# A change to a kernel

A Trainium2 kernel in Tile for eight cores. Each change is traced through the code before it is run; then its result is given, and at the end why.

## The inputs

From the reference program:

~~~python
D_MODEL = 1024
BATCH = 1
SEQ = 1024
DEPTH = 1
HEAD_DIM = 64
A_HEADS = 4
A_VDIM = 2 * HEAD_DIM
B_HEADS = 8
B_KV_HEADS = 2
B_WINDOW = 128
C_HEADS = 8
C_KV_HEADS = 2
CMP_BLOCK = 32
CMP_STRIDE = 16
CMP_HIDDEN = 256
SEL_BLOCK = 64
N_SELECT = 16
C_WINDOW = 512
MIX_WIDTH = B_HEADS * HEAD_DIM
N_BRANCH = 3
D_FF = 4 * D_MODEL
NUM_BUCKETS = 32
MAX_DISTANCE = 128
TOTAL_HEADS = A_HEADS + B_HEADS + C_HEADS
Q_BLOCK = 128
SEL_Q_BLOCK = 64
NEG_INF = -1e30
FORCE_BONUS = 1e4
EPS = 1e-6
SPLIT_SIZES = (
    A_HEADS * 2 * HEAD_DIM,
    A_HEADS * 2 * HEAD_DIM,
    A_HEADS * A_VDIM,
    B_HEADS * HEAD_DIM,
    B_KV_HEADS * HEAD_DIM,
    B_KV_HEADS * HEAD_DIM,
    C_HEADS * HEAD_DIM,
    6 * C_KV_HEADS * HEAD_DIM,
    C_HEADS * 3,
    N_BRANCH * D_MODEL,
)
IN_COLS = sum(SPLIT_SIZES)
kernel_name = 'hybrid_gated_diffattn_swa_nsa'
_drawn_inputs = setup_float32
def setup_float32(seed: int = 0) -> dict:
    key = jax.random.key(0)
    ks = jax.random.split(key, 17)
    def nrm(k, shape, scale):
        return jax.random.normal(k, shape, jnp.float32) * scale
    return {
        'x': nrm(ks[0], (BATCH, SEQ, D_MODEL), 1.0),
        'w_in': nrm(ks[1], (DEPTH, D_MODEL, IN_COLS), D_MODEL ** -0.5),
        'qk_gain': 1.0 + nrm(ks[2], (DEPTH, 8, HEAD_DIM), 0.1),
        'diff_lambda': nrm(ks[3], (DEPTH, 4, HEAD_DIM), 0.1),
        'diff_subln': 1.0 + nrm(ks[4], (DEPTH, A_VDIM), 0.1),
        'sinks': nrm(ks[5], (DEPTH, B_HEADS), 0.5),
        'cmp_pos': nrm(ks[6], (DEPTH, 2, CMP_BLOCK, HEAD_DIM), 0.5),
        'cmp_w1': nrm(ks[7], (DEPTH, 2, CMP_BLOCK * HEAD_DIM, CMP_HIDDEN), (CMP_BLOCK * HEAD_DIM) ** -0.5),
        'cmp_w2': nrm(ks[8], (DEPTH, 2, CMP_HIDDEN, HEAD_DIM), CMP_HIDDEN ** -0.5),
        'w_branch': nrm(ks[9], (DEPTH, N_BRANCH, MIX_WIDTH, D_MODEL), MIX_WIDTH ** -0.5),
        'w_out': nrm(ks[10], (DEPTH, D_MODEL, D_MODEL), D_MODEL ** -0.5),
        'norm_mix': 1.0 + nrm(ks[11], (DEPTH, D_MODEL), 0.1),
        'norm_mlp': 1.0 + nrm(ks[12], (DEPTH, D_MODEL), 0.1),
        'w_up': nrm(ks[13], (DEPTH, D_MODEL, D_FF), D_MODEL ** -0.5),
        'w_down': nrm(ks[14], (DEPTH, D_FF, D_MODEL), D_FF ** -0.5),
        'rel_bias': nrm(ks[15], (NUM_BUCKETS, TOTAL_HEADS), 0.5),
    }
def setup_float32(seed=0):
    import zlib
    import numpy as np
    out = dict(_drawn_inputs(seed))
    spreads = {}
    factors = {'diff_lambda': 8.0, 'sinks': 8.0}
    for name, (base, spread) in spreads.items():
        noise = np.random.default_rng([zlib.crc32(name.encode()), seed]).standard_normal(out[name].shape)
        drawn = base * np.exp(spread * noise) if base else spread * noise
        out[name] = __import__('jax').numpy.asarray(drawn.astype(out[name].dtype))
    for name, factor in factors.items():
        out[name] = (out[name] * factor).astype(out[name].dtype)
    return out
def setup_inputs():
    return {k: jnp.asarray(v).astype(jnp.bfloat16) for k, v in setup_float32(0).items()}
~~~

## The kernel

This version passes the check below. Parts that the changes do not touch are left out, as marked.

~~~python
import contextlib
import math
import ml_dtypes
import numpy as np
import concourse.bass as bass
import concourse.tile as tile
from concourse import mybir
BF = mybir.dt.bfloat16
F32 = mybir.dt.float32
ALU = mybir.AluOpType
ACT = mybir.ActivationFunctionType
AX = mybir.AxisListType
GROUPS = [list(range(8))]
NEG = -1e30
EPS = 1e-6
LAM_INIT = 0.8 - 0.6 * math.exp(0.0)
SAFE = 60.0
VS, VW, VG, F1 = 384, 449, 514, 518
VA, VB = 0, 129
# ... lines 20 to 57 left out
def kernel(tc, ins, outs):
    nc = tc.nc
    out = outs[0]
    pid = nc.sync.partition_id()
    x = ins["x"][0]
    w_in = ins["w_in"][0].rearrange("(k p) c -> p k c", p=128)
    cdram = nc.inline_tensor(_constants().astype(ml_dtypes.bfloat16), name="consts")
    odram = nc.inline_tensor(_onehot().astype(ml_dtypes.bfloat16), name="onehot")
    gdram = nc.dram_tensor("gband", [40, 384], BF)
    es = contextlib.ExitStack()
    with es:
# ... lines 69 to 74 stand in the diff
        ps_o = es.enter_context(tc.psum_pool(name="ps_o", bufs=2))
        ps_g = es.enter_context(tc.psum_pool(name="ps_g", bufs=2))
        def S():
            return ps_s.tile([128, 1024], F32, name="s", tag="s")
        def T():
            return ps_s.tile([128, 1024], BF, name="t", tag="s")
        def O():
            return ps_o.tile([128, 512], F32, name="o")
        def G():
            return ps_g.tile([128, 512], F32, name="g")
        slots = [wp.tile([128, 4096], BF, name=f"w{i}") for i in range(12)]
        def W(slot):
            return slots[slot]
        def view(t, a, b):
            return t[:, 0:a * b].rearrange("p (a b) -> p a b", b=b)
        recent = []
        hold = None
        def gld(out, in_, free=False):
            d = nc.sync.dma_start(out=out, in_=in_)
            if not free:
                if recent and (len(recent) >= DEPTH or recent[0] is hold):
                    tc.add_manual_dep(d.ins, recent[max(0, len(recent) - DEPTH)].ins.name, mybir.DependencyInfo(mybir.DependencyClass.Sync, mybir.DependencyReason.DATA), reason="short queue")
                recent.append(d)
            return d
        def wload(src, slot, free=False):
            _, a, b = src.shape
            v = view(W(slot), a, b)
            for h in range(2):
                sl = slice(h * a // 2, (h + 1) * a // 2)
                gld(v[:, sl], src[:, sl], free)
            return v
        def cols(c0, n):
            return w_in[:, :, c0:c0 + n]
        xt = big.tile([128, 1024], BF, name="xt")
        zone1 = big.tile([128, 1536], BF, name="zone1")
        zone2 = big.tile([128, 1024], BF, name="zone2")
        ptc = big.tile([64, 1024], BF, name="ptc")
        hT = big.tile([128, 8, 128], BF, name="hT")
        zx = big.tile([128, 1024], F32, name="zx")
        gld(xt[:], x, True)
        gmix = cp.tile([128, 1024], BF, name="gmix")
        gld(gmix[:], ins["norm_mix"][0:1, :].broadcast_to([128, 1024]), True)
        cst = cp.tile([128, 2048], BF, name="cst")
# ... lines 118 to 123 left out
        ident = cst[:, 0:128]
        ones64 = cst[:, 128:256]
        anti = cst[:, 256:384]
        wc = [wload(cols(2304, 512), 0, True)]
# ... lines 128 to 133 stand in the diff
        for s in range(2):
            pb = O()
            nc.tensor.matmul(pb[0:20, 0:384], rb[:], ohm[:, s * 384:(s + 1) * 384], start=True, stop=True)
            nc.vector.tensor_copy(band[:, s, :], pb[0:20, 0:384])
        gld(gdram[:, :].rearrange("(h s) u -> h s u", s=2), band[:], True)
        hank = []
        for nm, row in (("hA", (pid // 2) * 2), ("hB", (pid + 4) * 2 + 1), ("hC", (pid + 12) * 2)):
            t = cp.tile([128, 256], BF, name=nm)
            g0 = gdram[bass.ds(row, 1), 0:256]
# ... lines 143 to 171 stand in the diff
        nc.vector.memset(onet[:], 1.0)
        mhalf = cp.tile([128, 8], F32, name="mhalf")
        nc.vector.memset(mhalf[:], -0.5)
# ... lines 175 to 180 left out
        def rms_T(src, g, late):
            junk = wk.tile([128, 1024], BF, name="junk", tag="h")
# ... lines 183 to 197 left out
        hall = big.tile([128, 8, 8, 128], BF, name="hall")
        with tc.collective(replica_groups=GROUPS, shared_outs=[hall[:]], sems=1) as cc:
            inc = cc.remote_dma_broadcast_einops(hall[:].rearrange("p r k t -> p r (k t)"), hT[:].rearrange("p k t -> p (k t)"), remote_sem=cc.sems[0], repeat="R p f -> S p R f")
            cc.wait_inc(cc.sems[0], inc, acquire=[hall[:]])
# ... lines 202 to 208 left out
        gk = cp.tile([128, 1], F32, name="gk")
# ... lines 210 to 228 left out
            sq = wk.tile([128, 512], F32, name="sq", tag="sq", bufs=3)
# ... lines 230 to 262 left out
        pt = T()
# ... lines 264 to 266 left out
        pt = T()
# ... lines 268 to 270 left out
                nc.tensor.transpose(pt[:, j * 128:(j + 1) * 128], stk[:, a, g, :], ident)
        for a in range(2):
            for g in range(2):
# ... lines 274 to 279 stand in the diff
            cc.wait_inc(cc.sems[0], inc, acquire=[dst1[:]])
        qab = big.tile([128, 1024], BF, name="qab")
        kab = big.tile([128, 1024], BF, name="kab")
        vab = big.tile([128, 8, 194], BF, name="vab")
        for c in (VA + 128, VB + 64):
            nc.gpsimd.memset(vab[:, :, c:c + 1], 1.0)
        vc = cp.tile([64, 65], BF, name="vc")
# ... lines 287 to 327 stand in the diff
                for k in range(8):
                    nc.tensor.matmul(p[:, j * 192:(j + 1) * 192], hall[:, r + j, k, :], wab[:, k, 256:448], start=(k == 0), stop=(k == 7))
            pv = p[:, 0:384].rearrange("p (j c) -> p j c", c=192)
            nc.vector.tensor_copy(vab[:, r:r + 2, VA:VA + 128], pv[:, :, 0:128])
            nc.vector.tensor_copy(vab[:, r:r + 2, VB:VB + 64], pv[:, :, 128:192])
        def gates(n, hf):
            p = G()
            for k in range(8):
                nc.tensor.matmul(p[:], wmg[:, k, n * 128:(n + 1) * 128], hall[:, hf * 4:(hf + 1) * 4, k, :], start=(k == 0), stop=(k == 7))
            th = wk.tile([128, 512], BF, name="th", tag="th")
            nc.scalar.activation(th[:], p[:], ACT.Tanh, scale=0.5)
            nc.vector.tensor_scalar(out=gsrc[:, hf * 4:(hf + 1) * 4, n, :], in0=th[:].rearrange("p (r t) -> p r t", t=128), scalar1=1.0, scalar2=0.5, op0=ALU.add, op1=ALU.mult)
        def compress_in():
# ... lines 341 to 343 left out
            xc = src1[:].rearrange("p s f -> p (s f)")[:, 0:2048].rearrange("p (j n) -> p j n", n=64)
            raw = view(zone2, 16, 64)
            nc.vector.tensor_copy(raw.rearrange("p j (r n) -> p r n j", n=8), dst1[:, :, 256:384].rearrange("p r (n j) -> p r n j", j=16))
            for hf in range(2):
                nc.vector.tensor_tensor(
                    xc[:, hf * 16:(hf + 1) * 16, 0:63], raw[:, :, hf:hf + 63],
                    _bc(posT[:, hf * 16:(hf + 1) * 16].unsqueeze(2), [128, 16, 63]), ALU.add)
            return xc
        def compress(xc):
            u = wk.tile([128, 4, 64], F32, name="gu", tag="kn0", bufs=1)
            sp = S()
            pos_ = [sp[:, 0:512], sp[:, 512:1024]]
            for hf in range(2):
                for jj in range(32):
                    for a in range(2):
                        nc.tensor.matmul(pos_[a][:, hf * 64:hf * 64 + 63], cw1[jj // 16][a * 64:(a + 1) * 64, jj % 16, hf * 128:(hf + 1) * 128],
                                         xc[a * 64:(a + 1) * 64, jj, 0:63], start=(jj == 0), stop=(jj == 31))
            for a in range(2):
                nc.vector.tensor_copy(u[:, 2 * a:2 * a + 2, 0:63], pos_[a][:, 0:128].rearrange("p (h n) -> p h n", n=64)[:, :, 0:63])
            uv = u[:, :, 0:63]
            u2 = wk.tile([128, 4, 64], F32, name="gu2", tag="kn1", bufs=2)
            u3 = wk.tile([128, 4, 64], F32, name="gu3", tag="kn1", bufs=2)
            gel = wk.tile([128, 4, 64], BF, name="gel", bufs=1)
            nc.vector.tensor_tensor(u2[:, :, 0:63], uv, uv, ALU.mult)
            nc.vector.tensor_scalar(out=u2[:, :, 0:63], in0=u2[:, :, 0:63], scalar1=0.044715, scalar2=1.0, op0=ALU.mult, op1=ALU.add)
            nc.vector.tensor_tensor(u3[:, :, 0:63], u2[:, :, 0:63], uv, ALU.mult)
            nc.vector.tensor_scalar(out=u3[:, :, 0:63], in0=u3[:, :, 0:63], scalar1=-2.0 * math.sqrt(2.0 / math.pi), scalar2=80.0, op0=ALU.mult, op1=ALU.min)
# ... lines 371 to 375 left out
        def compress_out(gel):
# ... lines 377 to 389 left out
            kcn = wk.tile([64, 64], BF, name="kcn", bufs=1)
            nc.vector.scalar_tensor_tensor(out=kcn[0:63, :], in0=kcv[0:63, 0:64], scalar=krs[0:63, :], in1=gcomb[0:63, 2, :], op0=ALU.mult, op1=ALU.mult)
            return kcn
        def compress_key(kcn):
            pt = T()
            nc.tensor.transpose(pt[0:64, 0:63], kcn[0:63, :], ident[0:63, 0:63])
            nc.vector.tensor_copy(kcT[:, 0:63], pt[0:64, 0:63])
        def qT(kind, a, b):
            if kind in "AB":
                r = 0 if kind == "A" else 64
                return qab[r:r + 64, a * 128:b * 128]
            r = 0 if kind == "S" else 64
            return dst1[r:r + 64, a:b, 0:128]
        def kT(kind, a, b):
            if kind in "AB":
                r = 0 if kind == "A" else 64
                return kab[r:r + 64, a * 128:b * 128]
            r = 0 if kind == "S" else 64
            return dst1[r:r + 64, a:b, 128:256]
        def vV(kind, kb, v0, dv):
            return (vab if kind in "AB" else dst1)[:, kb, v0:v0 + dv]
        def load_wb():
# ... lines 412 to 434 stand in the diff
                cc.wait_inc(cc.sems[0], inc, acquire=[dst])
        gd = src1[:].rearrange("p s f -> p (s f)")[:, 0:3072].rearrange("p (r n t) -> p r n t", r=8, n=3)
        def send_ab():
# ... lines 438 to 501 stand in the diff
                nc.vector.tensor_scalar_mul(src2[:, i, 0:128], po[:, 0:128], rs[:, 0:1])
# ... lines 503 to 512 stand in the diff
                nc.vector.reciprocal(rs[:], rs[:])
                nc.vector.tensor_tensor(rs[:], rs[:], dst1[:, i, VG:VG + 3], ALU.mult)
                acc = wk.tile([128, 64], F32, name="acc")
                nc.vector.tensor_scalar_mul(acc[:], po[:, 0:64], rs[:, 0:1])
                nc.vector.scalar_tensor_tensor(out=acc[:], in0=po[:, 65:129], scalar=rs[:, 1:2], in1=acc[:], op0=ALU.mult, op1=ALU.add)
                nc.vector.scalar_tensor_tensor(out=src2c[:, i, :], in0=po[:, 130:194], scalar=rs[:, 2:3], in1=acc[:], op0=ALU.mult, op1=ALU.add)
            def compressed():
                sp = S()
                for h in range(2):
                    nc.tensor.matmul(sp[0:63, h * 512:(h + 1) * 512], kcT[:, 0:63], dst1[0:64, h * 4:(h + 1) * 4, 0:128], start=True, stop=True, skip_group_check=True)
                nc.scalar.activation(ptc[0:63, :], sp[0:63, :], ACT.Exp)
# ... lines 524 to 591 stand in the diff
                q = qT(kind, i, i + 1)
                mm = []
                for b0 in range(lo, i + 1, 4):
                    b1 = min(b0 + 4, i + 1)
                    c0 = (b0 - lo) * 128
# ... lines 597 to 611 left out
            def softmax_pv(sp, nk, vfn, dv, extra_max=None):
                nm = sm.tile([128, 1], F32, name="nm")
# ... lines 614 to 620 stand in the diff
                nb = (nk + 127) // 128
# ... lines 622 to 629 stand in the diff
                for b in range(nb):
                    nc.tensor.matmul(po[:, 0:dv], pT[0:w, b * 128:(b + 1) * 128], vfn(b), start=(b == 0), stop=(b == nb - 1))
# ... lines 632 to 634 left out
            for i in range(8):
                sp, nk = scores(i, "A", 0, hA, False)
                po, rs, _ = softmax_pv(sp, nk, lambda b: vab[:, b, VA:VA + 128], 128)
# ... lines 638 to 643 left out
                es_ = sm.tile([128, 1], F32, name="es")
# ... lines 645 to 663 left out
                po, rs, _ = softmax_pv(sp, nk, lambda b: dst1[:, b, VS:VS + 64], 64)
# ... lines 665 to 668 left out
                lo = max(0, i - 4)
                sp, nk = scores(i, "W", lo, hC, i >= 4)
                po, rs, _ = softmax_pv(sp, nk, lambda b: dst1[:, lo + b, VW:VW + 64], 64)
                ri = sm.tile([128, 1], F32, name="ri")
                nc.vector.reciprocal(ri[:], rs[:])
# ... lines 674 to 719 stand in the diff
                for j in range(2):
                    for n in range(2):
                        o_ = p[:, (j * 2 + n) * 128:(j * 2 + n + 1) * 128]
                        for k in range(4):
                            nc.tensor.matmul(o_, wb[n][:, k, (r + j) * 128:(r + j + 1) * 128], mixT[:, n * 4 + k, :], start=(k == 0), stop=(k == 3))
                t = wk.tile([128, 2, 2, 128], F32, name="yt", tag="sq", bufs=3)
                nc.vector.tensor_tensor(t[:], p[:].rearrange("p (j n t) -> p j n t", j=2, n=2), gd[:, r:r + 2, 0:2, :], ALU.mult)
                nc.vector.tensor_tensor(yacc[:, r:r + 2, :], t[:, :, 0], t[:, :, 1], ALU.add)
            load_wu(7)
            load_wd(0)
            mc = nc.scalar.copy(mix[:, 8:12].rearrange("p a (b d) -> p (a b) d", d=64), dst2c[:])
            turn_mix(2, nc.vector.tensor_copy)
            yT = view(zone2, 8, 128)
            for r in range(0, 8, 4):
                p = O()
                for j in range(4):
                    for k in range(4):
                        nc.tensor.matmul(p[:, j * 128:(j + 1) * 128], wb[2][:, k, (r + j) * 128:(r + j + 1) * 128], mixT[:, 8 + k, :], start=(k == 0), stop=(k == 3))
                t = wk.tile([128, 4, 128], F32, name="yt", tag="sq", bufs=3)
                nc.vector.tensor_tensor(t[:], p[:].rearrange("p (j t) -> p j t", j=4), gd[:, r:r + 4, 2, :], ALU.mult)
                nc.vector.tensor_tensor(yT[:, r:r + 4, :], t[:], yacc[:, r:r + 4, :], ALU.add)
            load_wd(1)
            for i in range(4, 7):
                load_wu(i)
            x2 = zx
            p = S()
            for hf in range(2):
                for k in range(8):
                    nc.tensor.matmul(p[:, hf * 512:(hf + 1) * 512], yT[:, k, :], wo[hf][:, k, :], start=(k == 0), stop=(k == 7))
                c = slice(hf * 512, (hf + 1) * 512)
                nc.vector.tensor_tensor(x2[:, c], p[:, c], xt[:, c], ALU.add)
            load_wd(2)
            load_wd(3)
            rms_T(x2[:], gmlp[:], True)
            aT = hall[:].rearrange("p r k t -> p (r k) t")[:, 0:32]
            for i in range(8):
                p = (O, G)[i % 2]()
                for j in range(4):
                    for k in range(8):
# ... lines 759 to 764 left out
            for qt in range(4):
                c = slice(qt * 256, (qt + 1) * 256)
                pf = (O, G)[qt % 2]()
                for k in range(32):
# ... lines 769 to 775 stand in the diff
                nc.sync.dma_start(out=out[0].rearrange("(r p) f -> p r f", p=128)[:, :, c], in_=ev)
~~~

## The check

Each version is built for the chip and then run in the instruction-level simulator with its race detector on. The run must end, and the outputs must be finite and agree with the reference within bounds. A version can fail by a data race, a semaphore race, a deadlock, NaN or inf, wrong values, a read of memory that it has not written, or a refusal by the build. The simulator fills memory that was never written with NaN and refuses most reads of bytes that still belong to an earlier tile. Tile gives a tile its slot at its first write; tiles of one tag take their slots in the order in which the code first writes them, while other ready work may be reordered; a deadlock over slots is found when the kernel is built.

## Change 1, to the kernel above

~~~diff
--- before.py
+++ after.py
@@ -69,6 +69,7 @@
         cp = es.enter_context(tc.sbuf_pool(name="const", bufs=1))
         wp = es.enter_context(tc.sbuf_pool(name="weights", bufs=1))
         big = es.enter_context(tc.sbuf_pool(name="big", bufs=1))
+        rp = es.enter_context(tc.sbuf_pool(name="ring", bufs=5))
         wk = es.enter_context(tc.sbuf_pool(name="work", bufs=2))
         sm = es.enter_context(tc.sbuf_pool(name="small", bufs=4))
         ps_s = es.enter_context(tc.psum_pool(name="ps_s", bufs=2))
@@ -128,6 +129,21 @@
         wc.append(wload(cols(2816, 512), 1, True))
         gains = cp.tile([128, 8, 64], BF, name="gains")
         gld(gains[:], ins["qk_gain"][0:1].broadcast_to([128, 8, 64]), True)
+        prm = cp.tile([1, 648], BF, name="prm")
+        gld(prm[:, 0:640], ins["rel_bias"][:, :].rearrange("a b -> (a b)").unsqueeze(0), True)
+        gld(prm[:, 640:648], ins["sinks"][0:1, :], True)
+        sink = cp.tile([128, 1], BF, name="sink")
+        gld(sink[:], ins["sinks"][0:1, bass.ds(pid, 1)].broadcast_to([128, 1]), True)
+        cpos = cp.tile([32, 2, 64], BF, name="cpos")
+        gld(cpos[:], ins["cmp_pos"][0].rearrange("a b c -> b a c"), True)
+        cw2 = cp.tile([128, 2, 2, 64], BF, name="cw2")
+        gld(cw2[:], ins["cmp_w2"][0].rearrange("a (k p) d -> p a k d", p=128), True)
+        dlam = cp.tile([128, 4, 64], BF, name="dlam")
+        subln = cp.tile([128, 128], BF, name="subln")
+        gmlp = cp.tile([128, 1024], BF, name="gmlp")
+        gld(dlam[:], ins["diff_lambda"][0:1].broadcast_to([128, 4, 64]), True)
+        gld(subln[:], ins["diff_subln"][0:1].broadcast_to([128, 128]), True)
+        gld(gmlp[:], ins["norm_mlp"][0:1].broadcast_to([128, 1024]), True)
         wc.append(wload(cols(3328, 280), 2, True))
         nc.scalar.preload_act_table_set("natural_log_exp_and_others")
         band = cp.tile([20, 2, 384], BF, name="band")
@@ -143,29 +159,19 @@
             gld(t[:], bass.AP(g0.tensor, g0.offset, [[1, 128], [1, 256]]), True)
             hank.append(t)
         hA, hB, hC = hank
-        prm = cp.tile([1, 648], BF, name="prm")
-        gld(prm[:, 0:640], ins["rel_bias"][:, :].rearrange("a b -> (a b)").unsqueeze(0), True)
-        gld(prm[:, 640:648], ins["sinks"][0:1, :], True)
         wab = view(W(3), 8, 448)
         for o, c0, n in ((0, pid * 64, 64), (64, pid * 64 + 1536, 64), (128, pid * 64 + 512, 64),
                          (192, (pid // 4) * 64 + 2048, 64), (256, (pid // 2) * 128 + 1024, 128), (384, (pid // 4) * 64 + 2176, 64)):
             gld(wab[:, :, o:o + n], w_in[:, :, bass.ds(c0, n)])
         wmg = view(W(6), 8, 384)
-        for n in range(3):
-            gld(wmg[:, :, n * 128:(n + 1) * 128], w_in[:, :, bass.ds(pid * 128 + (3608 + n * 1024), 128)])
-        gld(cst[:, 384:2048], cdram[:, 384:2048], True)
-        cpos = cp.tile([32, 2, 64], BF, name="cpos")
-        gld(cpos[:], ins["cmp_pos"][0].rearrange("a b c -> b a c"), True)
-        cw2 = cp.tile([128, 2, 2, 64], BF, name="cw2")
-        gld(cw2[:], ins["cmp_w2"][0].rearrange("a (k p) d -> p a k d", p=128), True)
-        sink = cp.tile([128, 1], BF, name="sink")
-        gld(sink[:], ins["sinks"][0:1, bass.ds(pid, 1)].broadcast_to([128, 1]), True)
-        cw1 = []
-        for hv in range(2):
-            t = view(W(4 + hv), 16, 256)
-            for a in range(2):
-                gld(t[a * 64:(a + 1) * 64], ins["cmp_w1"][0, a, hv * 1024:(hv + 1) * 1024].rearrange("(j d) h -> d j h", d=64))
-            cw1.append(t)
+        cw1 = [view(W(4 + hv), 16, 256) for hv in range(2)]
+        def load_mid():
+            for n in range(3):
+                gld(wmg[:, :, n * 128:(n + 1) * 128], w_in[:, :, bass.ds(pid * 128 + (3608 + n * 1024), 128)])
+            gld(cst[:, 384:2048], cdram[:, 384:2048], True)
+            for hv in range(2):
+                for a in range(2):
+                    gld(cw1[hv][a * 64:(a + 1) * 64], ins["cmp_w1"][0, a, hv * 1024:(hv + 1) * 1024].rearrange("(j d) h -> d j h", d=64))
         epst = cp.tile([128, 1], F32, name="epst")
         nc.vector.memset(epst[:], EPS)
         onet = cp.tile([128, 1], F32, name="onet")
@@ -274,6 +280,25 @@
                 j = a * 2 + g
                 e = nc.vector.tensor_copy if g else nc.scalar.copy
                 e(src1[:, g * 4:(g + 1) * 4, 128 + a * 128:256 + a * 128], _bc(pt[:, j * 128:(j + 1) * 128].unsqueeze(1), [128, 4, 128]))
+        ebt = [cp.tile([128, 256], BF, name="eb" + nm) for nm in "ABC"]
+        eA, eB, eC = ebt
+        for eb, hk in zip(ebt, hank):
+            pb = O()
+            nc.tensor.matmul(pb[:, 0:256], anti, hk[:], start=True, stop=True)
+            nc.scalar.activation(eb[:], pb[:, 0:256], ACT.Exp)
+        nlam = cp.tile([128, 1], F32, name="nlam")
+        lt = wk.tile([128, 2, 64], F32, name="lt", bufs=1)
+        lv = dlam[:].rearrange("p (a b) d -> p a b d", b=2)
+        nc.vector.tensor_tensor(lt[:], lv[:, :, 0, :], lv[:, :, 1, :], ALU.mult)
+        ls = sm.tile([128, 2], F32, name="ls")
+        nc.vector.tensor_reduce(ls[:], lt[:], AX.X, ALU.add)
+        nc.scalar.activation(ls[:], ls[:], ACT.Exp)
+        nc.vector.tensor_tensor(nlam[:], ls[:, 1:2], ls[:, 0:1], ALU.subtract)
+        nc.vector.tensor_scalar_add(nlam[:], nlam[:], -LAM_INIT)
+        esk = cp.tile([128, 5], F32, name="esk")
+        nc.vector.memset(esk[:], 0.0)
+        nc.vector.memset(esk[:, 2:3], 1e-35)
+        nc.scalar.activation(esk[:, 1:2], sink[:], ACT.Exp)
         dst1 = big.tile([128, 8, F1], BF, name="dst1")
         with tc.collective(replica_groups=GROUPS, shared_outs=[dst1[:]], sems=1) as cc:
             inc = cc.remote_dma_broadcast_einops(dst1[:], src1[:], remote_sem=cc.sems[0], rearrange="R p S f -> S p R f")
@@ -287,41 +312,40 @@
         nc.vector.memset(vc[:], 1.0)
         kcT = cp.tile([64, 64], BF, name="kcT")
         posT = cp.tile([128, 32], BF, name="posT")
-        ebt = [cp.tile([128, 256], BF, name="eb" + nm) for nm in "ABC"]
-        eA, eB, eC = ebt
         src2 = big.tile([128, 8, 192], BF, name="src2")
         src2c = big.tile([128, 8, 64], BF, name="src2c")
         dst2 = big.tile([128, 8, 192], BF, name="dst2")
         dst2c = big.tile([128, 8, 64], BF, name="dst2c")
         gsrc = big.tile([128, 8, 3, 128], BF, name="gsrc")
-        dlam = cp.tile([128, 4, 64], BF, name="dlam")
-        subln = cp.tile([128, 128], BF, name="subln")
-        gmlp = cp.tile([128, 1024], BF, name="gmlp")
-        nlam = cp.tile([128, 1], F32, name="nlam")
         mixt = big.tile([128, 12, 128], BF, name="mixt")
-        arena = [W(7 + i) for i in range(4)]
-        def bands():
-            for eb, hk in zip(ebt, hank):
-                pb = O()
-                nc.tensor.matmul(pb[:, 0:256], anti, hk[:], start=True, stop=True)
-                nc.scalar.activation(eb[:], pb[:, 0:256], ACT.Exp)
-        def project_t(tt, hf):
-            dst = (qab, kab)[tt]
-            c = slice(hf * 512, (hf + 1) * 512)
-            p = G()
-            for k in range(8):
-                nc.tensor.matmul(p[:], wab[:, k, tt * 128:(tt + 1) * 128], hall[:, hf * 4:(hf + 1) * 4, k, :], start=(k == 0), stop=(k == 7))
-            sq = wk.tile([128, 512], BF, name="sqt", tag="th")
-            nc.scalar.activation(sq[:], p[:], ACT.Square)
-            ms = O()
-            nc.tensor.matmul(ms[:], ones64, sq[:], start=True, stop=True)
-            rt = wk.tile([128, 512], F32, name="rt", tag="sq", bufs=3)
-            nc.scalar.activation(rt[:], ms[:], ACT.Ln, bias=epst[:])
-            nc.scalar.activation(rt[:], rt[:], ACT.Exp, scale=-0.5)
-            if tt == 0:
-                nc.vector.tensor_tensor(dst[:, c], p[:], rt[:], ALU.mult)
-            else:
-                nc.vector.scalar_tensor_tensor(out=dst[:, c], in0=p[:], scalar=gk[:], in1=rt[:], op0=ALU.mult, op1=ALU.mult)
+        def project_qk(fill):
+            p = [S(), S()]
+            def main(tt, hf):
+                for k in range(8):
+                    nc.tensor.matmul(p[tt][:, hf * 512:(hf + 1) * 512], wab[:, k, tt * 128:(tt + 1) * 128], hall[:, hf * 4:(hf + 1) * 4, k, :], start=(k == 0), stop=(k == 7))
+            def norm(tt, hf):
+                c = slice(hf * 512, (hf + 1) * 512)
+                dst = (qab, kab)[tt]
+                sq = wk.tile([128, 512], BF, name="sqt", tag="th")
+                nc.scalar.activation(sq[:], p[tt][:, c], ACT.Square)
+                ms = O()
+                nc.tensor.matmul(ms[:], ones64, sq[:], start=True, stop=True)
+                rt = wk.tile([128, 512], F32, name="rt", tag="sq", bufs=3)
+                nc.scalar.activation(rt[:], ms[:], ACT.Ln, bias=epst[:])
+                nc.scalar.activation(rt[:], rt[:], ACT.Exp, scale=-0.5)
+                if tt == 0:
+                    nc.vector.tensor_tensor(dst[:, c], p[tt][:, c], rt[:], ALU.mult)
+                else:
+                    nc.vector.scalar_tensor_tensor(out=dst[:, c], in0=p[tt][:, c], scalar=gk[:], in1=rt[:], op0=ALU.mult, op1=ALU.mult)
+            main(0, 0)
+            main(1, 0)
+            norm(0, 0)
+            main(0, 1)
+            norm(1, 0)
+            main(1, 1)
+            norm(0, 1)
+            fill()
+            norm(1, 1)
         def project_v(r):
             p = G()
             for j in range(2):
@@ -412,23 +436,13 @@
             return [wload(ins["w_branch"][0, n].rearrange("(k p) c -> p k c", p=128), (11, 0, 1)[n]) for n in range(3)]
         def load_wo(i):
             return wload(ins["w_out"][0].rearrange("(k p) c -> p k c", p=128)[:, :, i * 512:(i + 1) * 512], 2 + i)
+        SU = (7, 8, 9, 10, 4, 5, 6, 11)
+        SD = (0, 1, 2, 3, 7, 8, 9, 10)
         def load_wu(i):
-            return wload(ins["w_up"][0].rearrange("(k p) c -> p k c", p=128)[:, :, i * 512:(i + 1) * 512], 4 + i)
+            return wload(ins["w_up"][0].rearrange("(k p) c -> p k c", p=128)[:, :, i * 512:(i + 1) * 512], SU[i])
         def load_wd(i):
             hf, k = divmod(i, 4)
-            return wload(ins["w_down"][0][k * 1024:(k + 1) * 1024, hf * 512:(hf + 1) * 512].rearrange("(k p) c -> p k c", p=128), i)
-        def small():
-            gld(dlam[:], ins["diff_lambda"][0:1].broadcast_to([128, 4, 64]), True)
-            gld(subln[:], ins["diff_subln"][0:1].broadcast_to([128, 128]), True)
-            gld(gmlp[:], ins["norm_mlp"][0:1].broadcast_to([128, 1024]), True)
-            lt = wk.tile([128, 2, 64], F32, name="lt", bufs=1)
-            lv = dlam[:].rearrange("p (a b) d -> p a b d", b=2)
-            nc.vector.tensor_tensor(lt[:], lv[:, :, 0, :], lv[:, :, 1, :], ALU.mult)
-            ls = sm.tile([128, 2], F32, name="ls")
-            nc.vector.tensor_reduce(ls[:], lt[:], AX.X, ALU.add)
-            nc.scalar.activation(ls[:], ls[:], ACT.Exp)
-            nc.vector.tensor_tensor(nlam[:], ls[:, 1:2], ls[:, 0:1], ALU.subtract)
-            nc.vector.tensor_scalar_add(nlam[:], nlam[:], -LAM_INIT)
+            return wload(ins["w_down"][0][k * 1024:(k + 1) * 1024, hf * 512:(hf + 1) * 512].rearrange("(k p) c -> p k c", p=128), SD[i])
         def exchange(dst, src):
             with tc.collective(replica_groups=GROUPS, shared_outs=[dst], sems=1) as cc:
                 inc = cc.remote_dma_broadcast_einops(dst, src, remote_sem=cc.sems[0], rearrange="R p S f -> S p R f")
@@ -438,64 +452,89 @@
             exchange(dst2[:], src2[:])
         def send_gates():
             exchange(gd.rearrange("p r n t -> p r (n t)"), gsrc[:].rearrange("p r n t -> p r (n t)"))
+        mix = view(zone1, 12, 128)
+        mixT = mixt
+        def turn_mix(q, e):
+            pt = T()
+            for j in range(4):
+                nc.tensor.transpose(pt[:, j * 128:(j + 1) * 128], mix[:, q * 4 + j, :], ident)
+            e(mixT[:, q * 4:(q + 1) * 4].rearrange("p a b -> p (a b)"), pt[:, 0:512])
+        def mix_ab():
+            nc.scalar.copy(mix[:, 4:8].rearrange("p a (b d) -> p (a b) d", d=64), dst2[:, :, 128:192])
+            turn_mix(1, nc.vector.tensor_copy)
+            oa = wk.tile([128, 4, 128], F32, name="oa", tag="sq", bufs=3)
+            d2 = dst2[:].rearrange("p (h c) f -> p h c f", c=2)
+            nc.vector.scalar_tensor_tensor(out=oa[:], in0=d2[:, :, 1, 0:128], scalar=nlam[:], in1=d2[:, :, 0, 0:128], op0=ALU.mult, op1=ALU.add)
+            osq = wk.tile([128, 4, 128], F32, name="osq", tag="sq", bufs=3)
+            nc.scalar.activation(osq[:], oa[:], ACT.Square)
+            oss = sm.tile([128, 4], F32, name="oss")
+            nc.vector.tensor_reduce(oss[:], osq[:], AX.X, ALU.add)
+            nc.vector.tensor_scalar(out=oss[:], in0=oss[:], scalar1=1.0 / 128, scalar2=EPS, op0=ALU.mult, op1=ALU.add)
+            ors = sm.tile([128, 4], F32, name="ors")
+            nc.gpsimd.tensor_tensor(ors[:], oss[:], mhalf[:, 0:4], ALU.pow)
+            nc.vector.tensor_scalar_mul(ors[:], ors[:], 1.0 - LAM_INIT)
+            for h in range(4):
+                nc.vector.scalar_tensor_tensor(out=mix[:, h, :], in0=oa[:, h, :], scalar=ors[:, h:h + 1], in1=subln[:], op0=ALU.mult, op1=ALU.mult)
+            turn_mix(0, nc.scalar.copy)
         def attend_plain():
-            esk = sm.tile([128, 5], F32, name="esk")
-            nc.vector.memset(esk[:], 0.0)
-            nc.vector.memset(esk[:, 2:3], 1e-35)
-            nc.scalar.activation(esk[:, 1:2], sink[:], ACT.Exp)
-            kinds = {"A": (0, eA, 8), "B": (64, eB, 2), "S": (0, eC, 8), "W": (64, eC, 5)}
+            spans = {"A": (0, eA, 8), "B": (64, eB, 2), "S": (0, eC, 8), "W": (64, eC, 5)}
+            def blocks(kind, order):
+                return [(kind, i, kb) for i in order for kb in range(i, max(-1, i - spans[kind][2]), -1)]
+            def tiles(x, y):
+                x, y, made = list(x), list(y), []
+                while x or y:
+                    lo = [(b, c * 128) for c, b in enumerate(x[:4])]
+                    x = x[4:]
+                    src = y or x
+                    hi = [(b, 512 + c * 128) for c, b in enumerate(src[:4])]
+                    del src[:4]
+                    made.append((lo, hi))
+                return made
             where = {}
-            def step(j, segs):
+            def step(lohi):
+                lo, hi = lohi
                 sp = S()
-                off = 0
-                mm = []
-                band = []
-                for kind, kb in segs:
-                    row, eb, span = kinds[kind]
-                    n = min(8, kb + span) - kb
-                    for q in range(n):
-                        where[kind, kb, kb + q] = (j, off + q * 128)
-                    band.append((off, min(n, 2) * 128, eb[:, 0:min(n, 2) * 128]))
-                    if kind == "W" and n == 5:
-                        band.append((off + 512, 128, cst[:, 512:640]))
-                    o = off
-                    while o < off + n * 128:
-                        e = min(off + n * 128, (o // 512 + 1) * 512)
-                        qa = kb + (o - off) // 128
-                        qe = kb + (e - off) // 128
-                        mm.append((sp[:, o:e], kT(kind, kb, kb + 1), qT(kind, qa, qe)))
-                        o = e
-                    off += n * 128
-                def post():
-                    a = next(a for a in range(4) if room[a] >= off)
-                    pt = arena[a][:, 4096 - room[a]:4096 - room[a] + off]
-                    room[a] -= off
-                    nc.scalar.activation(pt, sp[:, 0:off], ACT.Exp)
-                    for o, n, eb in band:
-                        nc.vector.tensor_tensor(pt[:, o:o + n], pt[:, o:o + n], eb, ALU.mult)
-                    pts[j] = pt
-                return mm, post
-            def run(steps):
-                made = [step(j, segs) for j, segs in steps]
+                pt = rp.tile([128, 1024], BF, name="pt")
+                at = {}
                 for x in range(4):
-                    for mm, _ in made:
-                        if x < len(mm):
-                            o_, l_, r_ = mm[x]
-                            nc.tensor.matmul(o_, l_, r_, start=True, stop=True, skip_group_check=True)
-                for _, post in made:
-                    post()
-            pts = {}
-            room = [4096] * 4
-            count = [0]
-            def go(*grp):
-                run([(count[0] + x, segs) for x, segs in enumerate(grp)])
-                count[0] += len(grp)
+                    for part in lohi:
+                        if x < len(part):
+                            (kind, i, kb), c = part[x]
+                            nc.tensor.matmul(sp[:, c:c + 128], kT(kind, kb, kb + 1), qT(kind, i, i + 1), start=True, stop=True, skip_group_check=True)
+                            where[kind, i, kb] = (pt, c)
+                            at[c] = (kind, i, kb)
+                nlo, nhi = len(lo) * 128, len(hi) * 128
+                if nlo == 512 or not nhi:
+                    spans_ = [(0, nlo + nhi)]
+                else:
+                    spans_ = [(0, nlo), (512, 512 + nhi)]
+                for a, b in spans_:
+                    if b > a:
+                        nc.scalar.activation(pt[:, a:b], sp[:, a:b], ACT.Exp)
+                done = set()
+                for c in sorted(at):
+                    kind, i, kb = at[c]
+                    if c in done:
+                        continue
+                    eb = spans[kind][1]
+                    if kb == i:
+                        n = 2 if at.get(c + 128) == (kind, i, i - 1) else 1
+                        nc.vector.tensor_tensor(pt[:, c:c + n * 128], pt[:, c:c + n * 128], eb[:, 0:n * 128], ALU.mult)
+                        if n == 2:
+                            done.add(c + 128)
+                    elif kb == i - 1:
+                        nc.vector.tensor_tensor(pt[:, c:c + 128], pt[:, c:c + 128], eb[:, 128:256], ALU.mult)
+                    elif kind == "W" and kb == i - 4:
+                        nc.vector.tensor_tensor(pt[:, c:c + 128], pt[:, c:c + 128], cst[:, 512:640], ALU.mult)
+            def weighted(po, kind, i, c0, v, v0, dv):
+                lo = max(0, i + 1 - spans[kind][2])
+                for kb in range(i, lo - 1, -1):
+                    pt, c = where[kind, i, kb]
+                    nc.tensor.matmul(po[:, c0:c0 + dv], pt[:, c:c + 128], v[:, kb, v0:v0 + dv], start=(kb == i), stop=(kb == lo), skip_group_check=True)
             def finish_ab(i):
                 po = O()
-                for kind, lo, c0, v0, dv in (("A", 0, 0, VA, 129), ("B", max(0, i - 1), 129, VB, 65)):
-                    for kb in range(lo, i + 1):
-                        j, c = where[kind, kb, i]
-                        nc.tensor.matmul(po[:, c0:c0 + dv], pts[j][:, c:c + 128], vab[:, kb, v0:v0 + dv], start=(kb == lo), stop=(kb == i), skip_group_check=True)
+                weighted(po, "A", i, 0, vab, VA, 129)
+                weighted(po, "B", i, 129, vab, VB, 65)
                 rs = sm.tile([128, 2], F32, name="rs2")
                 nc.vector.tensor_tensor(rs[:], po[:, 128:194:65], esk[:, 0:2], ALU.add)
                 nc.vector.reciprocal(rs[:], rs[:])
@@ -503,10 +542,8 @@
                 nc.vector.tensor_scalar_mul(src2[:, i, 128:192], po[:, 129:193], rs[:, 1:2])
             def finish_c(i):
                 po = O()
-                for kind, lo, c0, v0 in (("S", 0, 65, VS), ("W", max(0, i - 4), 130, VW)):
-                    for kb in range(lo, i + 1):
-                        j, c = where[kind, kb, i]
-                        nc.tensor.matmul(po[:, c0:c0 + 65], pts[j][:, c:c + 128], dst1[:, kb, v0:v0 + 65], start=(kb == lo), stop=(kb == i), skip_group_check=True)
+                weighted(po, "S", i, 65, dst1, VS, 65)
+                weighted(po, "W", i, 130, dst1, VW, 65)
                 nc.tensor.matmul(po[:, 0:65], ptc[0:63, i * 128:(i + 1) * 128], vc[0:63, :], start=True, stop=True, skip_group_check=True)
                 rs = sm.tile([128, 3], F32, name="rs3")
                 nc.vector.tensor_tensor(rs[:], po[:, 64:195:65], esk[:, 2:5], ALU.add)
@@ -524,68 +561,79 @@
                 nc.vector.tensor_tensor(ptc[0:63, :], ptc[0:63, :], cst[0:63, 1024:2048], ALU.mult)
             load_wb()
             load_wo(0)
-            project_v(0)
-            go([("A", 0)], [("B", 0)])
-            project_v(2)
-            go([("A", 1)], [("B", 1)])
+            for i in range(4):
+                load_wu(i)
+            project_qk(lambda: (project_v(0), project_v(2)))
+            ab = tiles(blocks("A", range(8)), blocks("B", range(8)))
+            cc_ = tiles(blocks("S", range(7, -1, -1)), blocks("W", range(7, -1, -1)))
+            step(ab[0])
             project_v(4)
-            go([("A", 2)], [("B", 2)])
+            step(ab[1])
             project_v(6)
             load_wo(1)
             finish_ab(0)
             finish_ab(1)
-            go([("A", 3)], [("B", 3)])
+            step(ab[2])
             xc = compress_in()
             finish_ab(2)
+            gates(0, 0)
+            step(ab[3])
+            gel = compress(xc)
+            load_wu(4)
+            load_wu(5)
             finish_ab(3)
-            go([("A", 4), ("A", 5)], [("B", 4), ("B", 5)])
-            gel = compress(xc)
-            load_wu(0)
-            load_wu(1)
-            go([("A", 6), ("A", 7)], [("B", 6), ("B", 7)])
+            step(ab[4])
+            gates(0, 1)
             finish_ab(4)
+            step(ab[5])
+            kcn = compress_out(gel)
+            gates(1, 0)
             finish_ab(5)
-            gates(0, 0)
+            step(ab[6])
+            compress_key(kcn)
+            gates(1, 1)
             finish_ab(6)
+            step(cc_[0])
             finish_ab(7)
             send_ab()
-            load_wu(3)
-            go([("S", 0)], [("W", 0)])
-            kcn = compress_out(gel)
-            gates(0, 1)
-            go([("S", 1)], [("W", 1)])
-            compress_key(kcn)
-            gates(1, 0)
-            go([("S", 2)], [("W", 2)])
             compressed()
-            gates(1, 1)
-            go([("S", 3)], [("W", 3)])
-            finish_c(0)
-            finish_c(1)
             gates(2, 0)
-            go([("S", 4), ("S", 5)], [("W", 4), ("W", 5)])
-            finish_c(2)
-            finish_c(3)
+            step(cc_[1])
             gates(2, 1)
             send_gates()
-            load_wu(2)
-            go([("S", 6), ("S", 7)], [("W", 6), ("W", 7)])
-            for i in range(4, 8):
+            load_wu(6)
+            step(cc_[2])
+            finish_c(7)
+            step(cc_[3])
+            step(cc_[4])
+            finish_c(6)
+            step(cc_[5])
+            step(cc_[6])
+            finish_c(5)
+            mix_ab()
+            step(cc_[7])
+            finish_c(4)
+            step(cc_[8])
+            for i in range(3, -1, -1):
                 finish_c(i)
         def attend_max():
             turn = [0]
+            ring = rp.tile([128, 4096], BF, name="ring", bufs=1)
             load_wb()
             load_wo(0)
+            for i in range(4):
+                load_wu(i)
+            project_qk(lambda: None)
             for r in range(0, 8, 2):
                 project_v(r)
             load_wo(1)
             compress_key(compress_out(compress(compress_in())))
-            load_wu(0)
-            load_wu(1)
+            load_wu(4)
+            load_wu(5)
             for n in range(3):
                 for hf in range(2):
                     gates(n, hf)
-            load_wu(2)
+            load_wu(6)
             def scores(i, kind, lo, hk, far_mask):
                 nk = (i + 1 - lo) * 128
                 sp = S()
@@ -614,7 +662,7 @@
                 nc.vector.tensor_reduce(nm[:], sp[:, 0:nk], AX.X, ALU.max, negate=True)
                 if extra_max is not None:
                     nc.vector.tensor_tensor(nm[:], nm[:], extra_max, ALU.min)
-                pr = arena[0][:, turn[0] * 1024:(turn[0] + 1) * 1024]
+                pr = ring[:, turn[0] * 1024:(turn[0] + 1) * 1024]
                 rs = sm.tile([128, 1], F32, name="rsum")
                 nc.scalar.activation(pr[:, 0:nk], sp[:, 0:nk], ACT.Exp, bias=nm[:], accum_out=rs[:])
                 pt = T()
@@ -622,8 +670,8 @@
                 for b in range(nb):
                     w = min(128, nk - b * 128)
                     nc.tensor.transpose(pt[0:w, b * 128:(b + 1) * 128], pr[:, b * 128:b * 128 + w], ident)
-                pT = arena[1][:, turn[0] * 1024:(turn[0] + 1) * 1024]
-                turn[0] = (turn[0] + 1) % 4
+                pT = ring[:, 2048 + turn[0] * 1024:3072 + turn[0] * 1024]
+                turn[0] = (turn[0] + 1) % 2
                 w = min(128, nk)
                 nc.vector.tensor_copy(pT[0:w, 0:nb * 128], pt[0:w, 0:nb * 128])
                 po = O()
@@ -674,46 +722,19 @@
                 nc.vector.tensor_tensor(ri[:], ri[:], gt[:, 2:3], ALU.mult)
                 nc.vector.scalar_tensor_tensor(out=src2c[:, i, :], in0=po[:, 0:64], scalar=ri[:], in1=acc[:], op0=ALU.mult, op1=ALU.add)
             send_ab()
-            load_wu(3)
             send_gates()
+            mix_ab()
         eng = [mybir.EngineType.PE, mybir.EngineType.Activation, mybir.EngineType.DVE, mybir.EngineType.SP, mybir.EngineType.Pool]
         val = {e: nc.values_load(flag[:, 0:1], engines=[e], min_val=0, max_val=1) for e in eng}
         for arm in tc.Switch(val, 2):
             recent.clear()
-            bands()
-            small()
-            for tt in range(2):
-                for hf in range(2):
-                    project_t(tt, hf)
+            load_mid()
             (attend_max if arm == 0 else attend_plain)()
             exchange(dst2c[:], src2c[:])
             wb = [view(W(i), 4, 1024) for i in (11, 0, 1)]
             wo = [view(W(2 + i), 8, 512) for i in range(2)]
-            wu = [view(W(4 + i), 8, 512) for i in range(8)]
-            wd = [view(W(i), 8, 512) for i in range(8)]
-            mix = view(zone1, 12, 128)
-            mixT = mixt
-            def turn_mix(q, e):
-                pt = T()
-                for j in range(4):
-                    nc.tensor.transpose(pt[:, j * 128:(j + 1) * 128], mix[:, q * 4 + j, :], ident)
-                e(mixT[:, q * 4:(q + 1) * 4].rearrange("p a b -> p (a b)"), pt[:, 0:512])
-            nc.scalar.copy(mix[:, 4:8].rearrange("p a (b d) -> p (a b) d", d=64), dst2[:, :, 128:192])
-            turn_mix(1, nc.vector.tensor_copy)
-            oa = wk.tile([128, 4, 128], F32, name="oa", tag="sq", bufs=3)
-            d2 = dst2[:].rearrange("p (h c) f -> p h c f", c=2)
-            nc.vector.scalar_tensor_tensor(out=oa[:], in0=d2[:, :, 1, 0:128], scalar=nlam[:], in1=d2[:, :, 0, 0:128], op0=ALU.mult, op1=ALU.add)
-            osq = wk.tile([128, 4, 128], F32, name="osq", tag="sq", bufs=3)
-            nc.scalar.activation(osq[:], oa[:], ACT.Square)
-            oss = sm.tile([128, 4], F32, name="oss")
-            nc.vector.tensor_reduce(oss[:], osq[:], AX.X, ALU.add)
-            nc.vector.tensor_scalar(out=oss[:], in0=oss[:], scalar1=1.0 / 128, scalar2=EPS, op0=ALU.mult, op1=ALU.add)
-            ors = sm.tile([128, 4], F32, name="ors")
-            nc.gpsimd.tensor_tensor(ors[:], oss[:], mhalf[:, 0:4], ALU.pow)
-            nc.vector.tensor_scalar_mul(ors[:], ors[:], 1.0 - LAM_INIT)
-            for h in range(4):
-                nc.vector.scalar_tensor_tensor(out=mix[:, h, :], in0=oa[:, h, :], scalar=ors[:, h:h + 1], in1=subln[:], op0=ALU.mult, op1=ALU.mult)
-            turn_mix(0, nc.scalar.copy)
+            wu = [view(W(i), 8, 512) for i in SU]
+            wd = [view(W(i), 8, 512) for i in SD]
             yacc = view(zx, 8, 128)
             for r in range(0, 8, 2):
                 p = O()
@@ -769,7 +790,7 @@
                     nc.tensor.matmul(pf[:, 0:256], aT[:, k, :], wd[qt // 2 * 4 + k // 8][:, k % 8, qt % 2 * 256:qt % 2 * 256 + 256], start=(k == 0), stop=(k == 31))
                 fin = zone1[:, qt * 256:(qt + 1) * 256]
                 nc.vector.tensor_tensor(fin, pf[:, 0:256], x2[:, c], ALU.add)
-                ev = view(W(8 + qt // 2), 16, 256)[:, qt % 2 * 8:qt % 2 * 8 + 8]
+                ev = view(W(4 + qt // 2), 16, 256)[:, qt % 2 * 8:qt % 2 * 8 + 8]
                 with tc.collective(replica_groups=GROUPS, shared_outs=[ev], sems=1) as cc:
                     inc = cc.remote_dma_broadcast_einops(ev, fin, remote_sem=cc.sems[0], repeat="R p f -> S p R f")
                     cc.wait_inc(cc.sems[0], inc, acquire=[ev])
~~~

### Trace

1. Hunks in order.
 - A pool `rp` named "ring" with `bufs=5` is opened in SBUF beside `cp`, `wp`, `big`, `wk` and `sm`.
 - Loads of `prm`, `sink`, `cpos`, `cw2`, `dlam`, `subln` and `gmlp` move earlier.
 - Loads of `wmg`, `cst[:, 384:2048]` and `cw1` move into `load_mid()`, called in each arm.
 - The `eb` bands, `nlam` and `esk` move ahead of the first exchange; `esk` moves from `sm` to `cp`.
 - `project_t` becomes `project_qk`, holding both `S()` tiles.
 - `arena` goes. `SU` and `SD` renumber the weight slots.
 - `mix_ab` moves into the arms.
 - `attend_plain` packs 128x128 blocks into `pt` tiles from `rp`; `attend_max` takes `ring` [128, 4096] from `rp`.
 - `ev` moves from slots 8, 9 to 4, 5.

2. Block lists. A has 1+2+...+8 = 36 blocks, B 15, S 36, W 1+2+3+4+5*4 = 30. For ab, tiles 0-2 take four A and four B, tile 3 takes A12-15 and B12-14, tiles 4 and 5 take A16-23 and A24-31, and tile 6 takes A32-35 with an empty `hi`. That is seven, matching `ab[0]`..`ab[6]`. For cc, tiles 0-6 are full, tile 7 has S28-31 and W28-29, tile 8 has S32-35: nine, matching `cc_[8]`. Each partial `hi` has `nlo == 512`, so the exponential covers (0,896), (0,768) or (0,512), exactly the written columns.

3. Can five `pt` slots deadlock? Tile ab5 can take ab0's slot, whose last reader is `finish_ab(2)` (A3, B3), issued before it. ab6 can take ab1's, last read by `finish_ab(4)` (B7), before it. cc0 can take ab2's, last read by `finish_ab(6)` (B11), before it. cc1 can take ab3's, last read by `finish_ab(7)` (B13, B14), before it. cc2, cc3 and cc4 can take those of ab4, ab5 and ab6, all read by then. cc5 can take cc0's, read by `finish_c(7)`; cc6 can take cc1's, last read by `finish_c(6)` (W5-7); cc7 can take cc2's, last read by `finish_c(5)` (W10, W11); cc8 can take cc3's, last read by `finish_c(4)` (W15). Every release precedes its reuse in code order, so no slot cycle exists.

4. Is every block made before it is consumed? `finish_ab(3)` needs A6-9 and B5-6, in ab1 and ab2. `finish_ab(7)` needs A28-35 in ab5 and ab6. `finish_c(5)` needs S15-20 and W10-14, in cc2 to cc5, all stepped. `finish_c(0)` needs S35 in cc8 and W29 in cc7. The `where` lookups all succeed.

5. PSUM. The pools use 4 + 2 + 2 = 8 banks. In a step, B or W rows 64-127 write bank 1 while A or S rows 0-63 write bank 0, so the Trainium skill's PSUM warning about different row tiles in one bank is respected. In ab4 and ab5 both halves use rows 0-63. Each score group is one start-and-stop matmul. In `finish_ab`, the A group stops before B's start clears the bank's bits, so no open partial sum is lost. `project_qk` gives each half its own bank, and `fill` uses `G()` only, so the held `S()` pair blocks nothing.

6. Masks. `eb[:, 0:128]` meets `kb == i`, `eb[:, 128:256]` meets `kb == i - 1`, and `cst[:, 512:640]` meets `kb == i - 4` for W. These are the offsets the old `step` used for q = kb, kb+1 and kb+4. A diagonal pair split over two tiles takes the `n = 1` and `elif` paths.

7. Weight slots. wu0-3 go to 7-10, free once `arena` is gone. wu4 and wu5 go to 4 and 5 after `compress(xc)`, the last reader of `cw1`. wu6 goes to 6 after the last `gates`. wu7 goes to 11 after the `wb[0]` loop. The unchanged `for i in range(4, 7): load_wu(i)` loads the same bytes again before use. wd4-7 would fall on wu0-3's slots; the lines that issue them are left out. `ev` on slots 4, 5 sits on wu4 and wu5, as it did before on 8, 9.

8. Moved tiles and `mix_ab`. `prm`, `sink`, `dlam` and `cpos` are loaded before their readers. `anti` lies in `cst[:, 256:384]`, outside the moved load. `mix_ab` reads `dst2` after the exchange that acquires it, in both arms, and the exchange order ab, gates, c is the same in both. In `attend_max`, `pr` uses ring columns 0-2047 and `pT` 2048-4095, with `turn` modulo 2; Tile orders that reuse.

9. Does the new pool fit? Growth: `pt` 5 x 2048 = 10240, `ring` 8192, together 18432 bytes per partition, with two tags and nothing given back, since `arena` was only a list of weight slots.
 - Weights: 12 x 8192 = 98304.
 - `big`, printed: xt 2048, zone1 3072, zone2 2048, ptc 2048, hT 2048, zx 4096, hall 16384, dst1 8288, qab 2048, kab 2048, vab 3104, src2 3072, src2c 1024, dst2 3072, dst2c 1024, gsrc 6144, mixt 3072: 64640.
 - `cp`, printed: gmix 2048, cst 4096, gains 1024, prm 1296, band 1536, three hankels 1536, three eb 1536, cpos 256, cw2 512, dlam 512, subln 256, gmlp 2048, about 390 of small ones: about 17040.
 - `wk`: junk 2 x 2048, sq 3 x 2048, th 2 x 1024, kn0 1024, kn1 2048, gel 512, kcn 128, lt 512, acc 512: 17024.

10. The old sum is about 197000 bytes without `src1`, whose allocation is left out; its exchange into `dst1` implies 8288 more, so about 205300. The Trainium skill's SBUF page gives 224 KiB active, about 208 KiB (212992 bytes) usable after the descriptor scratch. The old kernel fits. The new sum is about 215400 without `src1` and 223700 with it. Both exceed 212992, and the second by over 10 KiB, before `rb`, `gcomb` and other unprinted tiles. The pools stay open together in `es`, so no region is handed back. The sum would fit only if the whole 224 KiB (229376) were available.

11. Weighing. Schedule, slots, masks, banks and weight renumbering all close. The one fault is space: `rp` adds 18 KiB to a kernel whose printed tiles leave under 8 KiB. It would be met at build, before any run. The remaining doubt is how much scratch this build reserves. The forecast is a refusal for lack of SBUF space.

Verdict before the run: the build refuses it (chance of passing: 35 in 100).

### Result

The version was refused by the build.

~~~text
ValueError: Not enough space for pool "work" with 18.46875 kb per partition, max_allocated=0 in MemoryType.SB. There was 4.375 kb per partition left
Pool allocated at kernel.py:92
~~~

## Trying a fix

Step 9 found it: the 18 KiB pool `rp` precedes `wk`, so "work" asks for 18.46875 kb with 4.375 kb left, 14.09375 short, and "small" still follows. Only dropping the whole pool recovers enough; one weight slot, `W(10)`, holds four score tiles, and `wu3` loads later.

~~~diff
--- before.py
+++ after.py
@@ -70,5 +70,4 @@
         wp = es.enter_context(tc.sbuf_pool(name="weights", bufs=1))
         big = es.enter_context(tc.sbuf_pool(name="big", bufs=1))
-        rp = es.enter_context(tc.sbuf_pool(name="ring", bufs=5))
         wk = es.enter_context(tc.sbuf_pool(name="work", bufs=2))
         sm = es.enter_context(tc.sbuf_pool(name="small", bufs=4))
@@ -492,8 +491,10 @@
                 return made
             where = {}
+            turn = [0]
             def step(lohi):
                 lo, hi = lohi
                 sp = S()
-                pt = rp.tile([128, 1024], BF, name="pt")
+                pt = W(10)[:, turn[0] * 1024:(turn[0] + 1) * 1024]
+                turn[0] = (turn[0] + 1) % 4
                 at = {}
                 for x in range(4):
@@ -562,5 +563,5 @@
             load_wb()
             load_wo(0)
-            for i in range(4):
+            for i in range(3):
                 load_wu(i)
             project_qk(lambda: (project_v(0), project_v(2)))
@@ -590,10 +591,10 @@
             gates(1, 0)
             finish_ab(5)
-            step(ab[6])
             compress_key(kcn)
             gates(1, 1)
             finish_ab(6)
+            step(ab[6])
+            finish_ab(7)
             step(cc_[0])
-            finish_ab(7)
             send_ab()
             compressed()
@@ -609,9 +610,9 @@
             finish_c(6)
             step(cc_[5])
+            finish_c(5)
             step(cc_[6])
-            finish_c(5)
             mix_ab()
+            finish_c(4)
             step(cc_[7])
-            finish_c(4)
             step(cc_[8])
             for i in range(3, -1, -1):
@@ -619,8 +620,8 @@
         def attend_max():
             turn = [0]
-            ring = rp.tile([128, 4096], BF, name="ring", bufs=1)
+            ring = W(10)
             load_wb()
             load_wo(0)
-            for i in range(4):
+            for i in range(3):
                 load_wu(i)
             project_qk(lambda: None)
@@ -761,6 +762,5 @@
                 nc.vector.tensor_tensor(yT[:, r:r + 4, :], t[:], yacc[:, r:r + 4, :], ALU.add)
             load_wd(1)
-            for i in range(4, 7):
-                load_wu(i)
+            load_wu(3)
             x2 = zx
             p = S()
~~~

Without `rp`, 22.375 kb stand before "work", leaving 3.90625 kb for "small", about what the passing kernel had. Four regions need each last reader before the overwrite: `finish_ab(6)` now precedes `ab[6]`, `finish_ab(7)` precedes `cc_[0]`, `finish_c(5)` precedes `cc_[6]`, and `finish_c(4)` precedes `cc_[7]`. `load_wu(3)` replaces reloads of `wu4` to `wu6`. The risk lies in faults that the build refusal hid, such as register-addressed loads inside the arms. Chance of passing: 77 in 100.

The patched version passed the check.

The pass confirms that dropping `rp` cures the shortage; the patched version was not run on a chip. The patch gives up the fifth `pt` region and the early load of `wu3`, and moves score steps behind finishes. "Only dropping the whole pool recovers enough" is not shown: a 2 KiB remnant would leave 20.375 kb before "work", which is enough for it, and 1.90625 kb for "small", whose size no message gives. No run tested the reordering or the dropped reloads alone.

## Why change 1 failed

A pool holds the sum over its tags of `bufs` times the padded bytes of the tag's largest tile while it stays open, and pools open together must fit side by side; the builder's message applies that rule. Before the change the attention scratch lay in `arena`, views of slots 7 to 10 that `wp` had already counted. `load_wu(3)` followed the A and B work on slot 7, and `load_wu(i)` for 4 to 6 came after attention.

On a chip. The build refuses this version, so no program exists and nothing reaches a chip.

The trace in hindsight. Steps 9 and 10 decided it, and they hold. Step 1 is loose where it says that `mix_ab` moves into the arms: that code already stood under `for arm in tc.Switch(val, 2):`, and it moves into `attend_plain` and `attend_max`, ahead of `exchange(dst2c[:], src2c[:])`. Step 1 also calls the exchange into `dst1` the first, but the broadcast into `hall` stands before it and before the moved `eb`, `nlam` and `esk` code. Step 11 counts the inferred `src1` among the printed tiles when it says that they leave under 8 KiB.

The byte sums rested partly on left-out lines: `src1` was inferred, and the message's figure for "work", 18912 bytes, shows 1888 that the printed tiles do not account for. The doubt in step 10, that the sum might fit if all 224 KiB were available, is settled by the refusal.

The closures in steps 2 to 8 were not run for the failing version. The pass of the patched version bears out the masks and banks of `attend_plain` that it keeps only if the checked inputs select that arm; the lines that set `flag` are left out. It does not test the five-slot argument of step 3, since four regions in a new order took its place, nor the early load of `wu3`.

To carry over. When a change moves scratch from borrowed weight slots into a pool of its own, add bufs times the largest tile's padded bytes for every tag of that pool to the SBUF total, and count as freed only real allocations, not names for slots that remain.
